# A change to a kernel

A Trainium2 kernel in Tile. Each change is traced through the code before it is run; then its result is given, and at the end why.

## The inputs

From the reference program:

~~~python
D_MODEL = 1024
BATCH = 1
SEQ = 256
DEPTH = 1
D_MIX = D_MODEL
D_A = D_MIX // 2
D_B = D_MIX - D_A
N_HEADS_A = 8
HEAD_DIM_A = D_A // N_HEADS_A
N_GROUPS_B = 8
GROUP_DIM_B = D_B // N_GROUPS_B
CHUNK = 128
CONV_WIDTH = 31
D_IN = 2 * D_A + 2 * D_B
D_FF = -(-8 * D_MODEL // (3 * 256)) * 256
N_MOD = 6
EPS = 1e-6
CHUNK_2 = 64
MIX_WIDTH = D_MODEL
POOL_WIDTH = MIX_WIDTH // 2
POOL_WINDOWS = (2, 4, 8, 16)
POOL_GROUP = POOL_WIDTH // len(POOL_WINDOWS)
ATTN_HEADS = 8
HEAD_DIM = (MIX_WIDTH - POOL_WIDTH) // ATTN_HEADS
ATTN_WIDTH = ATTN_HEADS * HEAD_DIM
IDX_HEADS = 8
IDX_DIM = 64
TOPK_MAX = 256
Q_BLOCK = 128
ROPE_THETA = 10000.0
MEM_TOKENS = 256
MEM_HEADS = 4
MEM_HEAD_DIM = 128
MEM_WIDTH = MEM_HEADS * MEM_HEAD_DIM
N_GROUPS = 4
EXPERTS_PER_GROUP = 8
EXPERT_FF = 256
TOP_K_EXPERTS = 2
OFF_POOL = 0
OFF_Q = OFF_POOL + POOL_WIDTH
OFF_K = OFF_Q + ATTN_WIDTH
OFF_V = OFF_K + ATTN_WIDTH
OFF_QI = OFF_V + ATTN_WIDTH
OFF_KI = OFF_QI + IDX_HEADS * IDX_DIM
def setup_inputs(seed=0):
    out = dict(first_inputs(seed))
    for name, value in second_inputs(seed + 1).items():
        if name != "x":
            out[name + "_2"] = value
    return out
def setup_inputs(seed=0):
    import zlib
    import numpy as np
    out = dict(_drawn_inputs(seed))
    spreads = {}
    factors = {'a_ln_g': 3.538,
     'a_ln_b': 6.143,
     'b_conv_b': 2.86,
     'b_gn_b': 3.435,
     'mix_norm_2': 3.475,
     'pool_scale_2': 3.772,
     'q_norm_2': 8.0,
     'k_norm_2': 8.0,
     'idx_k_norm_2': 3.271,
     'xattn_norm_2': 8.0,
     'mem_norm_2': 8.0,
     'xattn_q_norm_2': 8.0,
     'xattn_k_norm_2': 8.0,
     'ffn_norm_2': 3.016,
     'router_group_b_2': 3.31,
     'router_expert_b_2': 6.293}
    for name, (base, spread) in spreads.items():
        noise = np.random.default_rng([zlib.crc32(name.encode()), seed]).standard_normal(out[name].shape)
        drawn = base * np.exp(spread * noise) if base else spread * noise
        out[name] = __import__('jax').numpy.asarray(drawn.astype(out[name].dtype))
    for name, factor in factors.items():
        out[name] = (out[name] * factor).astype(out[name].dtype)
    return out
~~~

## The kernel

This version passes the check below. Parts that the changes do not touch are left out, as marked.

~~~python
import numpy as np
import concourse.bass as bass
import concourse.tile as tile
from concourse import mybir
F32 = mybir.dt.float32
F32R = mybir.dt.float32r
I32 = mybir.dt.int32
U32 = mybir.dt.uint32
AF = mybir.ActivationFunctionType
ALU = mybir.AluOpType
AX = mybir.AxisListType
T, D, DA, DF = 256, 1024, 512, 2816
KT = D // 128
# ... lines 14 to 18 left out
VEC = [
# ... lines 20 to 22 left out
    ("q_norm", 1), ("k_norm", 1), ("ik_norm", 1), ("xn", 8), ("mn", 8), ("xq_norm", 1),
    ("xk_norm", 1), ("fn", 8),
# ... lines 25 to 69 left out
def layout(v):
# ... lines 71 to 84 left out
    vec = {
# ... lines 86 to 94 left out
        "xn": cols(g["xattn_norm_2"]), "mn": cols(g["mem_norm_2"]),
        "xq_norm": cols(g["xattn_q_norm_2"]), "xk_norm": cols(g["xattn_k_norm_2"]),
# ... lines 97 to 109 left out
    one = lambda a: np.broadcast_to(np.asarray(a).reshape(1, -1), (128, np.asarray(a).size))
    for name, arg in PLAN:
# ... lines 112 to 142 left out
        elif name == "mk":
            full(rowk(wkv[:, 0:512]))
        elif name == "mv":
# ... lines 146 to 160 left out
    stream = np.concatenate([a.reshape(-1) for a in w])
    wr = np.concatenate([g["router_group_w_2"][0], g["router_expert_w_2"][0]], axis=1)
    br = one(np.concatenate([g["router_group_b_2"][0], g["router_expert_b_2"][0]]))
    out = {
        "xt": fm(g["x"][0]), "mt": fm(g["mem_2"][0]), "cv": cv, "cst": constants(), "cosin": rope_tables(),
        "stream": stream,
        "wr": wr.reshape(KT, 128, 36).transpose(1, 0, 2), "br": br,
        "pw": g["pool_w_2"][0].transpose(1, 0, 2),
    }
    return {k: np.ascontiguousarray(a) for k, a in out.items()}
def plan():
    p = [("mk", 0), ("mv", 0)] + [("ada", i) for i in range(4)]
    p += [("in_gv", 0), ("in_gv", 1), ("misc", 0), ("in_v", 0), ("in_u", 0)]
    p += [("out", 0), ("ada", 4), ("ada", 5), ("out", 1)]
    p += [("ada", i) for i in range(6, 10)]
    late = list(LATE)
    for j in range(NF):
        p.append(("fin", j))
        if j % 2 == 1 or j == NF - 1:
            p.append(("fout", j // 2))
        if j >= 2 and late:
            p.append(late.pop(0))
    p += [("in2", i) for i in range(5)] + [("in2v", 0)]
    p += [("out2", 0), ("out2", 1), ("wq", 0), ("wo", 0)]
    for q in range(8):
        p += [("gu", (q, s)) for s in range(4)] + [("dn", (q, s)) for s in range(2)]
    return p
LATE = [("ada", 10), ("ada", 11)] + [("adaf", i) for i in range(4)]
PLAN = plan()
RAW = ("mk", "mv")
SPLIT = ("in_gv", "in_v", "in_u", "mk", "mv", "out", "fin", "fout", "in2", "in2v", "out2", "wq", "wo")
def size(name, arg):
    return {("in2", 4): 1024, ("fout", 5): 2048, ("misc", 0): 3072}.get(
        (name, arg), CHW)
NREG = 11
CONV_PE = (3,)
SETS = {AF.Silu: 1, AF.Sigmoid: 2, AF.Gelu: 3, AF.Sqrt: 4, AF.Exp: 5}
SHADOW = np.empty((128, CHW), np.int8)
BASE = SHADOW.__array_interface__["data"][0]
class Buf:
    def __init__(self, pool, n, real=None):
        self.pool, self.n, self.real = pool, n, real
        self.slot, self.keep, self.constant = None, False, False
        self.reset()
    def reset(self):
        self.reads, self.writes, self.left = [], [], 0
        self.first = self.last = None
        self.end, self.since = 0.0, 0
class View:
    def __init__(self, buf, arr, steps=()):
        self.buf, self.arr, self.steps = buf, arr, steps
    @property
    def shape(self):
        return list(self.arr.shape)
    def _step(self, arr, *step):
        return View(self.buf, arr, self.steps + (step,))
    def __getitem__(self, i):
        return self._step(self.arr[i], "__getitem__", (i,), {})
    def unsqueeze(self, d):
        return self._step(np.expand_dims(self.arr, d), "unsqueeze", (d,), {})
# ... lines 221 to 280 left out
def cost(eng, name, args, kw):
# ... lines 282 to 287 left out
    if eng == "tensor":
        mv = kw["in_"] if name == "transpose" else kw["rhs"]
        n = 128 if name == "transpose" else mv.free()
        fast = any(s[0] == "bitcast" for s in mv.steps)
# ... lines 292 to 294 left out
    if eng == "scalar":
        c = (0.05 if src.buf.pool == "B" else 0.094) + n / 1.2e3
        c += 0.093 * sum(isinstance(kw.get(k), View) for k in ("scale", "bias", "accum_out"))
# ... lines 298 to 310 left out
class Recorder:
    READS = ("in_", "in0", "in1", "lhsT", "rhs", "identity", "scalar", "scalar1", "scalar2",
             "scale", "bias", "in_max", "in_values", "in_to_replace")
# ... lines 314 to 357 left out
    def access(self, op, view, write):
        b = view.buf
# ... lines 360 to 368 left out
        if b.slot is None and b.pool and b not in op.new:
# ... lines 370 to 372 left out
        e = view.extent()
        if b.pool == "B":
            e = (0, 128, 0, 512)
        full = write and (b.pool == "B" or view.free() == e[3] - e[2])
# ... lines 377 to 393 left out
    def plan(self, prio):
# ... lines 395 to 409 left out
        end, done = [0.0] * n, [False] * n
# ... lines 411 to 432 left out
        while len(order) < n:
# ... lines 434 to 457 left out
            for b in op.new:
                if b not in place:
                    free = slots[b.pool]
                    k = place[b] = min((s, i) for i, s in enumerate(free) if s is not None)[1]
# ... lines 462 to 542 left out
        for op, op.start, op.end in order:
# ... lines 544 to 578 left out
def _build(tc, a, out, dbg, ctx):
# ... lines 580 to 589 left out
    V, S, G, PE, SY = (Engine(rec, e) for e in ("vector", "scalar", "gpsimd", "tensor", "sync"))
    buf = rec.buf
    def view(reg, lo, *dims, dt=F32):
        return rec.part(reg, lo, *dims, dt=dt)
    def Reg():
        return buf("R", CHW)
    def fixed(n, name, dt=F32, constant=True):
        return rec.fixed(const.tile([128, n], dt, name=name), n, constant)
    def small(*dims):
        return buf("s", *dims)
    def show(name, ap):
        if dbg is not None and name in dbg:
            SY.dma_start(out=dbg[name], in_=ap)
    offs, o = {}, 0
    for p in PLAN:
        offs[p] = o
        o += 128 * size(*p)
    loads = {}
    def take(name, arg):
        if (name, arg) in loads:
            return loads.pop((name, arg))
        n = size(name, arg)
        r = Reg()
        o = offs[name, arg]
        SY.dma_start(out=r[:, 0:n],
                     in_=a["stream"][o:o + 128 * n].rearrange("(p n) -> p n", p=128))
        return r
    rx = Reg()
    xt = view(rx, 0, KT, T)
    km = view(rx, 2048, 4, T)
    vm = view(rx, 3072, 2, 512)
    mt = view(rx, 2048, KT, T)
    cv, cst = fixed(NV, "cv"), fixed(NC_, "cst")
    wr_, br = fixed(KT * 36, "wr"), fixed(36, "br")
    wr = Recorder.shaped(wr_, (KT, 36))
    SY.dma_start(out=cv, in_=a["cv"])
    SY.dma_start(out=cst[:, 0:129], in_=a["cst"][:, 0:129])
    SY.dma_start(out=xt, in_=a["xt"])
    for _ in range(2):
        rec.host(Reg())
    def ahead(*ps):
        for p in ps:
            loads[p] = take(*p)
    def col(name, j=0):
        o = VOFF[name] + j
        return cv[:, o:o + 1]
    def cs(name, lo=0, hi=None, rows=128):
        hi = dict(CST)[name] if hi is None else hi
        return cst[0:rows, COFF[name] + lo:COFF[name] + hi]
    ident = cs("ident")
    ones = fixed(128, "ones")
    G.memset(ones, 1.0)
    inv_d = fixed(1, "inv_d")
    G.memset(inv_d, 1.0 / D)
    inv_a = fixed(1, "inv_a")
    G.memset(inv_a, 1.0 / DA)
    inv_h = fixed(1, "inv_h")
    G.memset(inv_h, 1.0 / 128)
    eps = fixed(1, "eps")
    G.memset(eps, EPS)
    order = []
    for p in PLAN:
        if p[0] == "fin":
            j = p[1]
            order += [(p, k) for k in range(4)]
            if j:
                order += [(("fout", (j - 1) // 2), 2 * ((j - 1) % 2) + k) for k in range(2)]
# ... lines 657 to 661 left out
    def piece(name):
        p, k = order.pop(next(i for i, (p, _) in enumerate(order) if p[0] == name))
# ... lines 664 to 666 left out
        if name in RAW:
            return (src,)
        b = buf("P", 2, 1024, dt=F32R)
        S.activation(out=b[:, 0], in_=src, func=AF.Copy)
        V.tensor_tensor(out=b[:, 1], in0=src, in1=b[:, 0], op=ALU.subtract)
        return b[:, 0], b[:, 1]
    def bank():
        return buf("B", 512)
# ... lines 675 to 679 left out
    def mm(ps, ls, rs, start, stop):
        for i in range(len(ls)):
            for j in range(len(rs) - i):
                last = i == len(ls) - 1
                PE.matmul(out=ps, lhsT=ls[i], rhs=rs[j], start=start and i + j == 0,
# ... lines 685 to 687 left out
    def dense(name, act_):
        w = piece(name)
        ps = bank()[:, 0:T]
        for k in range(KT):
            mm(ps, at(w, slice(None), slice(128 * k, 128 * k + 128)), at(act_, slice(None), k),
               k == 0, k == KT - 1)
        return ps
    def dense4(name, act_):
        two = [bank(), bank()]
        ps = [b[:, T * i:T * i + T] for b in two for i in range(2)]
        for i in range(4):
            w = piece(name)
            for kk in range(2):
                k = 2 * i + kk
                for n in range(4):
                    c = slice(512 * kk + 128 * n, 512 * kk + 128 * n + 128)
                    mm(ps[n], at(w, slice(None), c), at(act_, slice(None), k),
                       k == 0 and n % 2 == 0, k == KT - 1)
        return ps
    def moving(name, act_):
        ps = [bank(), bank()]
        for i in range(4):
            w = piece(name)
            for kk in range(2):
                k = 2 * i + kk
                c = slice(512 * kk, 512 * kk + 512)
                for t in range(2):
                    mm(ps[t], at(act_, slice(None), k, slice(128 * t, 128 * t + 128)),
                       at(w, slice(None), c), k == 0, k == KT - 1)
        return ps
# ... lines 718 to 728 left out
    def pair(reg, kt=KT, lo=0):
        return (view(reg, lo, kt, T, dt=F32R), view(reg, lo + kt * T, kt, T, dt=F32R))
    def split(dst, k, src, scale=None, bias=None):
        ah, al = dst
        if scale is not None:
            S.activation(out=ah[:, k], in_=src, func=AF.Copy, scale=scale)
            V.scalar_tensor_tensor(out=al[:, k], in0=src, scalar=scale, in1=ah[:, k],
                                   op0=ALU.mult, op1=ALU.subtract)
        elif bias is not None:
            S.activation(out=ah[:, k], in_=src, func=AF.Identity, bias=bias)
            V.scalar_tensor_tensor(out=al[:, k], in0=src, scalar=bias, in1=ah[:, k],
                                   op0=ALU.add, op1=ALU.subtract)
        else:
            S.activation(out=ah[:, k], in_=src, func=AF.Copy)
# ... lines 743 to 745 left out
    def tb(nm="tb"):
        return buf("T", T)
    class Sums:
        def __init__(self):
            self.acc, self.n = [], 0
        def add(self, src):
            i = self.n % 2
            self.n += 1
            if self.n <= 2:
                self.acc.append(buf("T", T))
            acc = self.acc[i]
            if self.n <= 2:
                S.activation(out=acc, in_=src, func=AF.Square)
                return
            q = buf("T", T)
            S.activation(out=q, in_=src, func=AF.Square)
            (G, V)[i].tensor_tensor(out=acc, in0=acc, in1=q, op=ALU.add)
    def rstd(out_, in_):
        S.activation(out=out_, in_=in_, func=AF.Sqrt, bias=eps[0:in_.shape[0], 0:1])
        V.reciprocal(out=out_, in_=out_)
    def square(r):
        r2 = small(2)
        V.tensor_tensor(out=r2, in0=r, in1=r, op=ALU.mult)
        return r2
    def rstd_by(out_, in_, r, r2):
        shape = [128, 2, in_.shape[2]]
        V.tensor_tensor(out=out_, in0=in_, in1=r2[:].unsqueeze(2).to_broadcast(shape), op=ALU.mult)
        rstd(out_, out_)
        V.tensor_tensor(out=out_, in0=out_, in1=r[:].unsqueeze(2).to_broadcast(shape), op=ALU.mult)
    def norm_col(accs, inv):
        ps = bank()
        for t in range(2):
            for i, acc in enumerate(accs):
                PE.matmul(out=ps[:, t:t + 1], lhsT=acc[:, 128 * t:128 * t + 128], rhs=inv,
                          start=(i == 0), stop=(i == len(accs) - 1))
        r = small(2)
        rstd(r, ps[:, 0:2])
        return r
    def norm_bc(r):
        dg = buf("T", 2, 128)
        ps = bank()
        for t in range(2):
            V.tensor_scalar(out=dg[:, t], in0=ident, scalar1=r[:, t:t + 1], scalar2=None,
                            op0=ALU.mult)
            PE.matmul(out=ps[:, 128 * t:128 * t + 128], lhsT=ones, rhs=dg[:, t], start=True,
                      stop=True)
        return ps[:, 0:T]
    def head_cols(sqs, by=None):
        n = len(sqs)
        ps = bank()
        p3 = ps[:, 0:4 * n].rearrange("p (t g) -> p t g", t=2)
        for t in range(2):
            for j in range(n):
                PE.matmul(out=p3[:, t, 2 * j:2 * j + 2], lhsT=sqs[j][:, 128 * t:128 * t + 128],
                          rhs=cs("half"), start=True, stop=True)
        r = small(2, 2 * n)
        if by:
            rstd_by(r, p3, *by)
# ... lines 804 to 806 left out
    def head_rows(r):
        ps = bank()
        rt = tb("rt")[0:8]
        for t in range(2):
            PE.transpose(out=ps[0:8, 128 * t:128 * t + 128], in_=r[:, t, 0:8], identity=ident)
        S.activation(out=rt, in_=ps[0:8, 0:T], func=AF.Copy)
        return rt
    def head_bc(rt, j):
        ps = bank()[:, 0:T]
        PE.matmul(out=ps, lhsT=cs("sel", 128 * j, 128 * j + 128, rows=8), rhs=rt, start=True,
                  stop=True)
        return ps
    ca = fixed(KT, "ca")
    S.activation(out=ca, in_=cv[:, VOFF["c"]:VOFF["c"] + 8], func=AF.Silu)
    cond = fixed(64, "cond")
    def ada_cols(name, i, s, one):
        base = 4 * i + (48 if name == "adaf" else 0)
        p2 = bank()
        for b in range(4):
            PE.matmul(out=p2[:, b:b + 1], lhsT=s[:, 128 * b:128 * b + 128], rhs=one, start=True,
                      stop=True)
        V.tensor_tensor(out=cond[:, base:base + 4], in0=p2[:, 0:4],
                        in1=cv[:, VOFF["ada_b"] + base:VOFF["ada_b"] + base + 4], op=ALU.add)
    def ada_pe(name, i):
        reg = take(name, i)
        w = view(reg, 0, KT, 512)
        s = buf("U", 512)
        ps = bank()
        for k in range(KT):
            j = k % 4
            PE.matmul(out=ps[32 * j:32 * j + 32], lhsT=ca[:, k:k + 1].to_broadcast([128, 32]), rhs=w[:, k], start=(k < 4),
                      stop=(k >= 4), tile_position=(0, 32 * j), skip_group_check=True)
        S.activation(out=s, in_=ps, func=AF.Copy)
        ada_cols(name, i, s, cs("e4"))
    def ada_v(name, i):
        reg = take(name, i)
        w = view(reg, 0, KT, 512)
        s = buf("U", 512)
        for k in range(KT):
            if k == 0:
                V.tensor_scalar(out=s, in0=w[:, 0], scalar1=ca[:, 0:1], scalar2=None, op0=ALU.mult)
            else:
                V.scalar_tensor_tensor(out=s, in0=w[:, k], scalar=ca[:, k:k + 1], in1=s,
                                       op0=ALU.mult, op1=ALU.add)
        ada_cols(name, i, s, ones[:, 0:1])
    def cd(i, k):
        return cond[:, 8 * i + k:8 * i + k + 1]
    def gain(name, i, tag):
        t = fixed(KT, tag)
        V.scalar_tensor_tensor(out=t, in0=cond[:, 8 * i:8 * i + 8], scalar=1.0,
                               in1=cv[:, VOFF[name]:VOFF[name] + 8], op0=ALU.add, op1=ALU.mult)
        return t
    def modulated(dst, src, g, rbc, i):
        for k in range(KT):
            t = ta()
            V.scalar_tensor_tensor(out=t, in0=src[:, k], scalar=g[:, k:k + 1], in1=rbc,
                                   op0=ALU.mult, op1=ALU.mult)
            split(dst, k, t, bias=cd(i, k))
    def normed(dst, k0, src, n, g, rbc):
        for j in range(n):
            t = ta()
            V.scalar_tensor_tensor(out=t, in0=src[:, j], scalar=col(g, j), in1=rbc, op0=ALU.mult,
                                   op1=ALU.mult)
            split(dst, k0 + j, t)
    r1 = Reg()
    def diagonal(j):
        d = Reg()[:, 0:128 * TAPS].rearrange("p (i n) -> p i n", i=TAPS)
        o = VOFF["taps"] + j * TAPS
        V.tensor_tensor(out=d, in0=ident.unsqueeze(1).to_broadcast([128, TAPS, 128]),
                        in1=cv[:, o:o + TAPS].unsqueeze(2).to_broadcast([128, TAPS, 128]),
                        op=ALU.mult)
        return d
    sums = Sums()
    for k in range(KT):
        sums.add(xt[:, k])
    rb = buf("T", T)
    S.activation(out=rb, in_=norm_bc(norm_col(sums.acc, inv_d)), func=AF.Copy)
    rxr = Reg()
    xr = view(rxr, 0, KT, T)
    diag = {j: diagonal(j) for j in CONV_PE}
    for k in range(KT):
        V.tensor_tensor(out=xr[:, k], in0=xt[:, k], in1=rb, op=ALU.mult)
    for i in range(4):
        ada_pe("ada", i)
        if i == 1:
            ahead(("in_gv", 0))
    g1 = gain("norm1_g", 1, "g1")
    SY.dma_start(out=cst[:, 129:], in_=a["cst"][:, 129:])
    h = pair(Reg())
    for k in range(KT):
        t = ta()
        V.tensor_scalar(out=t, in0=xr[:, k], scalar1=g1[:, k:k + 1], scalar2=cd(0, k),
                        op0=ALU.mult, op1=ALU.add)
        split(h, k, t)
    ypad = view(r1, 0, 4, TAPS - 1 + T)
    yc = view(r1, 1144, 4, T)
    vt = view(r1, 2168, 2, 512)
    G.memset(ypad[:, :, 0:TAPS - 1], 0.0)
    def conv_pe(j):
        ps = bank()[:, 0:T]
        for i in range(TAPS):
            PE.matmul(out=ps, lhsT=diag[j][:, i], rhs=ypad[:, j, i:i + T], start=(i == 0),
                      stop=(i == TAPS - 1))
        S.activation(out=yc[:, j], in_=ps, func=AF.Identity, bias=col("conv_b", j))
    def conv(js):
        for i in range(TAPS):
            for j in js:
                o = VOFF["taps"] + j * TAPS + i
                w, src = cv[:, o:o + 1], ypad[:, j, i:i + T]
                if j == 0:
                    if i == 0:
                        S.activation(out=yc[:, j], in_=src, func=AF.Identity, scale=w,
                                     bias=col("conv_b", j))
                    else:
                        q = buf("T", T)
                        S.activation(out=q, in_=src, func=AF.Copy, scale=w)
                        G.tensor_tensor(out=yc[:, j], in0=yc[:, j], in1=q, op=ALU.add)
                elif i == 0:
                    V.tensor_scalar(out=yc[:, j], in0=src, scalar1=w, scalar2=col("conv_b", j),
                                    op0=ALU.mult, op1=ALU.add)
                else:
                    V.scalar_tensor_tensor(out=yc[:, j], in0=src, scalar=w, in1=yc[:, j],
                                           op0=ALU.mult, op1=ALU.add)
    def glu(ps, j, sg):
        V.scalar_tensor_tensor(out=ypad[:, j, TAPS - 1:], in0=ps, scalar=col("b_val", j), in1=sg,
                               op0=ALU.add, op1=ALU.mult)
    def gate(ps, j):
        t = tb("sg")
        S.activation(out=t, in_=ps, func=AF.Sigmoid, bias=col("b_gate", j))
        return t
    ps = dense4("in_gv", h)
# ... lines 938 to 942 left out
        ps = dense("in_gv", h)
# ... lines 944 to 948 left out
    rows, sp, bsb = view(r2, 0, 3, 512), view(r2, 1536, 8, 128), view(r2, 2560, 4, 128)
    ya = view(r2, 3072, 4, T)
    G.affine_select(out=sp, in_=sp, pattern=[[0, 8], [1, 128]], compare_op=ALU.is_ge, fill=0.0,
                    base=0, channel_multiplier=-1)
    def v_norm(ps):
        for t in range(2):
            V.tensor_tensor(out=vt[:, t], in0=ps[t], in1=rows[:, 0], op=ALU.add)
        for t in range(2):
            S.activation(out=vt[:, t], in_=vt[:, t], func=AF.Gelu)
        mv = small(2, 2)
        for t in range(2):
            s6 = small(6)
            V.bn_stats(out=s6, in_=vt[:, t])
            V.bn_aggr(out=mv[:, t], in_=s6)
        rv = small(2)
        S.activation(out=rv, in_=mv[:, :, 1], func=AF.Sqrt, bias=eps[:, 0:1])
        V.reciprocal(out=rv, in_=rv)
        for t in range(2):
            V.tensor_scalar(out=vt[:, t], in0=vt[:, t], scalar1=mv[:, t, 0:1],
# ... lines 968 to 970 left out
        for t in range(2):
            V.tensor_tensor(out=vt[:, t], in0=vt[:, t], in1=rows[:, 2], op=ALU.add)
    v_norm(moving("in_v", h))
    for j in range(4):
        ps = dense("in_u", h)
        S.activation(out=ya[:, j], in_=ps, func=AF.Gelu, bias=col("b_u", j))
    suma = Sums()
    y = pair(Reg())
    def mix():
        for j in range(4):
            p2 = bank()
            for t in range(2):
                for e in range(2):
                    hh = 2 * j + e
                    PE.matmul(out=p2[64 * e:64 * e + 64, 128 * t:128 * t + 128],
# ... lines 986 to 988 left out
            V.tensor_tensor(out=mb.rearrange("p (t s) -> p t s", t=2),
                            in0=p2[:, 0:T].rearrange("p (t s) -> p t s", t=2),
                            in1=bsb[:, j].unsqueeze(1).to_broadcast([128, 2, 128]), op=ALU.add)
            V.tensor_tensor(out=ya[:, j], in0=mb, in1=ya[:, j], op=ALU.mult)
            suma.add(ya[:, j])
        show("ya", ya)
        bc = norm_bc(norm_col(suma.acc, inv_a))
        normed(y, 0, ya, 4, "on_a", bc)
    mix()
    sumb = Sums()
    def gn():
        sq4 = view(r1, 0, 4, T)
        for j in range(4):
            ps = bank()[:, 0:T]
            PE.matmul(out=ps, lhsT=cs("blk"), rhs=yc[:, j], start=True, stop=True)
            V.tensor_tensor(out=yc[:, j], in0=yc[:, j], in1=ps, op=ALU.subtract)
            S.activation(out=sq4[:, j], in_=yc[:, j], func=AF.Square)
        r = head_cols([sq4[:, j] for j in range(4)])
        rt = head_rows(r)
        for j in range(4):
            bc = head_bc(rt, j)
            V.scalar_tensor_tensor(out=yc[:, j], in0=yc[:, j], scalar=col("gn_g", j), in1=bc,
                                   op0=ALU.mult, op1=ALU.mult)
            S.activation(out=yc[:, j], in_=yc[:, j], func=AF.Silu, bias=col("gn_b", j))
            sumb.add(yc[:, j])
        show("yb", yc)
        normed(y, 4, yc, 4, "on_b", norm_bc(norm_col(sumb.acc, inv_a)))
# ... lines 1016 to 1022 left out
    def residual(gate):
        sq = Sums()
        def fin(n):
            if gate is None:
                V.tensor_tensor(out=xt[:, n], in0=ac[n], in1=xt[:, n], op=ALU.add)
            else:
                V.scalar_tensor_tensor(out=xt[:, n], in0=ac[n], scalar=cd(gate, n),
                                       in1=xt[:, n], op0=ALU.mult, op1=ALU.add)
            sq.add(xt[:, n])
        return sq, fin
# ... lines 1033 to 1035 left out
    rbc = norm_bc(norm_col(sq2.acc, inv_d))
    rb = buf("T", T)
    S.activation(out=rb, in_=rbc, func=AF.Copy)
# ... lines 1039 to 1041 left out
    h = pair(Reg())
    modulated(h, xt, g2, rb, 3)
    rhid = Reg()
# ... lines 1045 to 1047 left out
    hids = [(view(rhid, 2048 * i, 2, T, dt=F32R), view(rhid, 2048 * i + 512, 2, T, dt=F32R))
            for i in range(2)]
    def hidden(j, ps):
        for i in range(2):
            sg = tb("sg")
# ... lines 1053 to 1055 left out
    for j in range(NF):
        ps = dense4("fin", h)
# ... lines 1058 to 1065 left out
    rbf = norm_bc(norm_col(sqf.acc, inv_d))
    rb = buf("T", T)
    S.activation(out=rb, in_=rbf, func=AF.Copy)
    sqx = Sums()
    h = pair(Reg())
    for k in range(KT):
        t = ta()
        V.scalar_tensor_tensor(out=t, in0=xt[:, k], scalar=gf[:, k:k + 1], in1=rb, op0=ALU.mult,
                               op1=ALU.mult)
        S.activation(out=xt[:, k], in_=t, func=AF.Identity, bias=cd(6, k))
        split(h, k, xt[:, k], scale=col("mix_norm", k))
        sqx.add(xt[:, k])
    show("xf", xt)
    ri_ = Reg()
    zk, kd, ki = (view(ri_, 256 * i, T) for i in range(3))
    zq, qi = view(ri_, 768, 4, T), view(ri_, 1792, 4, T)
    NK = (128, 256)
    score = [view(ri_, 2816, 128), view(ri_, 2944, 256)]
    cosin = view(ri_, 3200, 2, T)
    SY.dma_start(out=cosin, in_=a["cosin"].rearrange("p (a n) -> p a n", a=2))
    rqk = Reg()
    qn, kn, vt = view(rqk, 0, 4, T), view(rqk, 1024, 4, T), view(rqk, 2048, 2, 512)
    sq4 = view(rqk, 3072, 4, T)
    rb = buf("T", T)
    rmx = norm_col(sqx.acc, inv_d)
    rmx = (rmx, square(rmx))
    S.activation(out=rb, in_=norm_bc(rmx[0]), func=AF.Copy)
    def rope(dst, src):
        ps = bank()[:, 0:T]
        PE.matmul(out=ps, lhsT=cs("perm"), rhs=src, start=True, stop=True)
        t = ta("rp")
        G.tensor_tensor(out=dst, in0=src, in1=cosin[:, 0], op=ALU.mult)
        V.tensor_tensor(out=t, in0=ps, in1=cosin[:, 1], op=ALU.mult)
        V.tensor_tensor(out=dst, in0=dst, in1=t, op=ALU.add)
    def unscaled(ps, dst):
        V.tensor_tensor(out=dst, in0=ps, in1=rb, op=ALU.mult)
    wi = small(2, 8)
    def key_index():
        q = tb("sq")
        S.activation(out=q, in_=zk, func=AF.Square)
        pd = bank()[:, 0:T]
        PE.matmul(out=pd, lhsT=cs("dup"), rhs=zk, start=True, stop=True)
        S.activation(out=kd, in_=pd, func=AF.Copy, scale=col("ik_norm"))
        ps = bank()
        for t in range(2):
            PE.matmul(out=ps[:, 8 * t:8 * t + 8], lhsT=zk[:, 128 * t:128 * t + 128],
                      rhs=cs("ident", 64, 72), start=True, stop=True)
        V.scalar_tensor_tensor(out=wi, in0=ps[:, 0:16].rearrange("p (t h) -> p t h", t=2),
                               scalar=(64.0 ** -0.5) * (8.0 ** -0.5),
                               in1=rmx[1][:].unsqueeze(2).to_broadcast([128, 2, 8]), op0=ALU.mult,
                               op1=ALU.mult)
        hc = head_cols([q], rmx)
        V.tensor_tensor(out=kd, in0=kd, in1=norm_bc(hc[:, :, 0]), op=ALU.mult)
        rope(ki, kd)
    LOW, MARK, NEG = -3.0e38, -3.3e38, -1.0e30
    def query_index():
# ... lines 1122 to 1125 left out
        for j in range(4):
            for t in range(2):
                two = [bank(), bank()]
                for e in range(2):
                    PE.matmul(out=two[e][:, 0:NK[t]],
                              lhsT=qi[64 * e:64 * e + 64, j, 128 * t:128 * t + 128],
                              rhs=ki[64 * e:64 * e + 64, 0:NK[t]], start=True, stop=True)
                for e in range(2):
# ... lines 1134 to 1139 left out
                    else:
                        V.scalar_tensor_tensor(out=score[t], in0=rl, scalar=wi[:, t, hh:hh + 1],
                                               in1=score[t], op0=ALU.mult, op1=ALU.add)
        for t in range(2):
            n = NK[t]
            V.memset(score[t][0:64, n - 64:n], LOW)
        show("score", score[1])
        for i in range(8):
            for t in range(2):
                b8 = small(8)
                V.max(out=b8, in_=score[t])
                V.match_replace(out=score[t], in_to_replace=b8, in_values=score[t], imm_value=MARK)
        for t in range(2):
            V.tensor_scalar(out=score[t], in0=score[t], scalar1=MARK, scalar2=NEG,
                            op0=ALU.not_equal, op1=ALU.mult)
    ps = dense4("in2", h)
    S.activation(out=zk, in_=ps[0], func=AF.Copy)
    for j in range(3):
        S.activation(out=zq[:, j], in_=ps[1 + j], func=AF.Copy)
    key_index()
    S.activation(out=zq[:, 3], in_=dense("in2", h), func=AF.Copy)
    query_index()
    def heads(dst, j, ps, g):
        z = tb("z")
        S.activation(out=z, in_=ps, func=AF.Copy, scale=col(g))
        S.activation(out=sq4[:, j], in_=ps, func=AF.Square)
        rope(dst[:, j], z)
    for j in range(4):
        heads(qn, j, dense("in2", h), "q_norm")
    rq = head_cols([sq4[:, j] for j in range(4)], rmx)
    V.tensor_scalar(out=rq, in0=rq, scalar1=64.0 ** -0.5, scalar2=None, op0=ALU.mult)
    SY.dma_start(out=mt, in_=a["mt"])
    ahead(("mk", 0))
    for j in range(4):
        heads(kn, j, dense("in2", h), "k_norm")
    def key_norm():
        rk = head_cols([sq4[:, j] for j in range(4)], rmx)
        rt = head_rows(rk)
        for j in range(4):
            V.tensor_tensor(out=kn[:, j], in0=kn[:, j], in1=head_bc(rt, j), op=ALU.mult)
        show("kn", kn)
    def memory():
        hm = (view(Reg(), 0, KT, T),)
        for k in range(KT):
            S.activation(out=hm[0][:, k], in_=mt[:, k], func=AF.Copy, scale=col("mn", k))
        sums = Sums()
        for k in range(KT):
            sums.add(mt[:, k])
        rmem = norm_col(sums.acc, inv_d)
        rmem2 = square(rmem)
        def k_norm_mem(j, ps):
            q = tb("sq")
            S.activation(out=q, in_=ps, func=AF.Square)
            S.activation(out=km[:, j], in_=ps, func=AF.Copy, scale=col("xk_norm"))
            p2 = bank()
            for t in range(2):
                PE.matmul(out=p2[:, t:t + 1], lhsT=q[:, 128 * t:128 * t + 128], rhs=inv_h, start=True,
                          stop=True)
            rk = small(2, 1)
            rstd_by(rk, p2[:, 0:2].unsqueeze(2), rmem, rmem2)
            V.tensor_tensor(out=km[:, j], in0=km[:, j], in1=norm_bc(rk[:, :, 0]), op=ALU.mult)
        for j, ps in enumerate(dense4("mk", hm)):
            k_norm_mem(j, ps)
        ps = moving("mv", hm)
        for t in range(2):
            S.activation(out=vm[:, t], in_=ps[t], func=AF.Copy, scale=rmem[:, t:t + 1])
    ry = Reg()
    y = pair(ry)
    lga, lgb = Reg(), Reg()
    pw = view(lgb, 2048, 4, 128)
    SY.dma_start(out=pw, in_=a["pw"])
    lg = [view(lga, 0, 8, 128), view(lga, 1024, 8, 256)]
    pt = [view(lga, 3072, 8, 128), view(lgb, 0, 8, 256)]
    def pool(j, ps):
        u = tb("u")
        unscaled(ps, u)
        win = 2 << j
        cur, step = u, 1
        while step < win:
            nx = ta("pl")
            S.activation(out=nx[:, 0:step], in_=cur[:, 0:step], func=AF.Copy)
            V.tensor_tensor(out=nx[:, step:T], in0=cur[:, step:T], in1=cur[:, 0:T - step],
                            op=ALU.add)
            cur, step = nx, 2 * step
        mx = tb("mx")
        V.scalar_tensor_tensor(out=mx[:, 16:T], in0=cur[:, 16:T], scalar=1.0 / win,
                               in1=u[:, 16:T], op0=ALU.mult, op1=ALU.subtract)
        V.tensor_tensor(out=mx[:, 0:16], in0=cur[:, 0:16], in1=cs("rec", 16 * j, 16 * j + 16),
                        op=ALU.mult)
        V.tensor_tensor(out=mx[:, 0:16], in0=mx[:, 0:16], in1=u[:, 0:16], op=ALU.subtract)
        p2 = bank()[:, 0:T]
        PE.matmul(out=p2, lhsT=pw[:, j], rhs=mx, start=True, stop=True)
        yp = ta("yp")
        S.activation(out=yp, in_=p2, func=AF.Copy, scale=col("pool_scale", j))
        split(y, j, yp)
    def attend():
        for j in range(4):
            for t in range(2):
                n = NK[t]
                two = [bank(), bank()]
                for e in range(2):
                    PE.matmul(out=two[e][:, 0:n],
                              lhsT=qn[64 * e:64 * e + 64, j, 128 * t:128 * t + 128],
                              rhs=kn[64 * e:64 * e + 64, j, 0:n], start=True, stop=True)
                for e in range(2):
                    hh = 2 * j + e
                    V.scalar_tensor_tensor(out=lg[t][:, hh], in0=two[e][:, 0:n],
                                           scalar=rq[:, t, hh:hh + 1], in1=score[t],
                                           op0=ALU.mult, op1=ALU.add)
        sums = []
        for t in range(2):
            mxn = small(8)
            V.reduce_max(out=mxn, in_=lg[t], axis=AX.X)
            V.tensor_scalar(out=mxn, in0=mxn, scalar1=-1.0, scalar2=None, op0=ALU.mult)
            sume = small(8)
            sums.append(sume)
# ... lines 1256 to 1258 left out
        return sums
    def attended(sums):
        for t in range(2):
            V.reciprocal(out=sums[t], in_=sums[t])
            for hh in range(8):
                dg = ta("dg")[:, 0:128]
                V.tensor_scalar(out=dg, in0=ident, scalar1=sums[t][:, hh:hh + 1], scalar2=None,
                                op0=ALU.mult)
                ps = bank()
                for s in range(t + 1):
                    PE.matmul(out=ps[:, 128 * s:128 * s + 128],
                              lhsT=lg[t][:, hh, 128 * s:128 * s + 128], rhs=dg, start=True,
                              stop=True)
                (S.copy if hh % 2 else V.tensor_copy)(out=pt[t][:, hh], in_=ps[:, 0:NK[t]])
        for j in range(4):
            ps = bank()[:, 0:T]
            for t in range(2):
                for s in range(t + 1):
                    for e in range(2):
                        hh = 2 * j + e
                        PE.matmul(out=ps[64 * e:64 * e + 64, 128 * t:128 * t + 128],
                                  lhsT=vt[:, s, 64 * hh:64 * hh + 64],
                                  rhs=pt[t][:, hh, 128 * s:128 * s + 128],
                                  start=(s == 0), stop=(s == t), skip_group_check=True)
            split(y, 4 + j, ps)
    key_norm()
    sums = attend()
    for j in range(4):
        pool(j, dense("in2", h))
    ps = moving("in2v", h)
    for t in range(2):
        S.activation(out=vt[:, t], in_=ps[t], func=AF.Copy, scale=rmx[0][:, t:t + 1])
    SY.dma_start(out=wr, in_=a["wr"])
    SY.dma_start(out=br, in_=a["br"])
    memory()
    attended(sums)
    ac = Accum()
    sq4_, fin = residual(None)
    accum("out2", ac, y, range(4), first=True)
    accum("out2", ac, y, range(4, 8), last=True, fin=fin)
    show("x3", xt)
    rh, rc1, rc2 = Reg(), Reg(), Reg()
    h, om = pair(rh), pair(rh, 4)
    qm = view(rc1, 0, 4, T)
    lm = [view(rc2, 1024 * t, 4, T) for t in range(2)]
    pm = view(rc2, 2048, 4, 2, T)
    for k in range(KT):
        split(h, k, xt[:, k], scale=col("xn", k))
    rx_ = norm_col(sq4_.acc, inv_d)
    ps = dense4("wq", h)
    pr = bank()
    for j in range(4):
        S.activation(out=qm[:, j], in_=ps[j], func=AF.Copy, scale=col("xq_norm"))
        q = tb("sq")
        S.activation(out=q, in_=ps[j], func=AF.Square)
        for t in range(2):
            PE.matmul(out=pr[:, 4 * t + j:4 * t + j + 1], lhsT=q[:, 128 * t:128 * t + 128],
                      rhs=inv_h, start=True, stop=True)
    rmq = small(2, 4)
    rstd_by(rmq, pr[:, 0:8].rearrange("p (t j) -> p t j", t=2), rx_, square(rx_))
    V.tensor_scalar(out=rmq, in0=rmq, scalar1=128.0 ** -0.5, scalar2=None, op0=ALU.mult)
    units = [(i, t) for i in range(2) for t in range(2)]
    sume = small(2, 4)
    for i, t in units:
        ps = bank()
        for jj in range(2):
            j = 2 * i + jj
            PE.matmul(out=ps[:, T * jj:T * jj + T], lhsT=qm[:, j, 128 * t:128 * t + 128],
                      rhs=km[:, j], start=True, stop=True)
        mxn = small(2)
        V.reduce_max(out=mxn, in_=ps.rearrange("p (j m) -> p j m", j=2), axis=AX.X)
        V.scalar_tensor_tensor(out=mxn, in0=mxn, scalar=-1.0, in1=rmq[:, t, 2 * i:2 * i + 2],
                               op0=ALU.mult, op1=ALU.mult)
        for jj in range(2):
            j = 2 * i + jj
            S.activation(out=lm[t][:, j], in_=ps[:, T * jj:T * jj + T], func=AF.Exp,
                         bias=mxn[:, jj:jj + 1], scale=rmq[:, t, j:j + 1],
                         accum_out=sume[:, t, j:j + 1])
    for i, t in units:
        V.reciprocal(out=sume[:, t, 2 * i:2 * i + 2], in_=sume[:, t, 2 * i:2 * i + 2])
        for jj in range(2):
# ... lines 1340 to 1343 left out
            ps = bank()
            for s in range(2):
                PE.matmul(out=ps[:, 128 * s:128 * s + 128], lhsT=lm[t][:, j, 128 * s:128 * s + 128],
# ... lines 1347 to 1350 left out
        if t == 1:
            for j in (2 * i, 2 * i + 1):
                ps = bank()[:, 0:T]
                for s in range(2):
                    PE.matmul(out=ps, lhsT=vm[:, s, 128 * j:128 * j + 128], rhs=pm[:, j, s],
# ... lines 1356 to 1361 left out
    hg = view(rx, 2048, KT, T)
    rd1 = Reg()
    ht = view(rd1, 0, 2, D)
    yes = [view(rd1, 2048 + 1024 * i, D) for i in range(2)]
    lgt = Recorder.shaped(fixed(80, "lgt", constant=False), (2, 40))
    G.memset(lgt, LOW)
    for k in range(KT):
        (V.tensor_scalar if k % 2 else G.tensor_scalar)(
            out=hg[:, k], in0=xt[:, k], scalar1=col("fn", k), scalar2=None, op0=ALU.mult)
    rf = norm_col(sq5.acc, inv_d)
    ps = bank()
    for t in range(2):
        for k in range(KT):
            PE.matmul(out=ps[:, 64 * t:64 * t + 36], lhsT=hg[:, k, 128 * t:128 * t + 128],
                      rhs=wr[:, k], start=(k == 0), stop=(k == KT - 1))
        V.scalar_tensor_tensor(out=lgt[:, t, 0:4], in0=ps[:, 64 * t:64 * t + 4],
                               scalar=rf[:, t:t + 1], in1=br[:, 0:4], op0=ALU.mult, op1=ALU.add)
        V.scalar_tensor_tensor(out=lgt[:, t, 8:40], in0=ps[:, 64 * t + 4:64 * t + 36],
                               scalar=rf[:, t:t + 1], in1=br[:, 4:36], op0=ALU.mult, op1=ALU.add)
    for t in range(2):
        for i in range(2):
            ps = bank()
            for kk in range(4):
                PE.transpose(out=ps[:, 128 * kk:128 * kk + 128],
                             in_=hg[:, 4 * i + kk, 128 * t:128 * t + 128], identity=ident)
            S.activation(out=ht[:, t, 512 * i:512 * i + 512], in_=ps, func=AF.Copy,
                         scale=rf[:, t:t + 1])
# ... lines 1389 to 1395 left out
        V.max(out=m8[:, t], in_=lgt[:, t, 0:8])
    V.tensor_scalar(out=ng[:, :, 0:1], in0=m8[:, :, 0:1], scalar1=-1.0, scalar2=None, op0=ALU.mult)
    for t in range(2):
        V.max_index(out=i8[:, t], in_max=m8[:, t], in_values=lgt[:, t, 0:8])
        S.activation(out=ex[:, t], in_=lgt[:, t, 0:4], func=AF.Exp, bias=ng[:, t, 0:1],
                     accum_out=ng[:, t, 1:2])
    V.tensor_copy(out=gi[:, :, 0:1], in_=i8[:, :, 0:1])
    for t in range(2):
        V.tensor_scalar(out=g4[:, t], in0=cs("iota", 0, 4), scalar1=gi[:, t, 0:1], scalar2=None,
                        op0=ALU.is_equal)
    for g in range(4):
        for t in range(2):
# ... lines 1408 to 1411 left out
            else:
                V.scalar_tensor_tensor(out=ei[:, t], in0=src, scalar=g4[:, t, g:g + 1],
                                       in1=ei[:, t], op0=ALU.mult, op1=ALU.add)
    for t in range(2):
        V.max(out=e8[:, t], in_=ei[:, t])
    V.tensor_tensor(out=ng[:, :, 2:3], in0=e8[:, :, 1:2], in1=e8[:, :, 0:1], op=ALU.subtract)
    S.activation(out=ng[:, :, 2:3], in_=ng[:, :, 2:3], func=AF.Exp)
    for t in range(2):
        V.max_index(out=j8[:, t], in_max=e8[:, t], in_values=ei[:, t])
    V.tensor_copy(out=gi[:, :, 1:3], in_=j8[:, :, 0:2])
    V.tensor_scalar(out=gi[:, :, 3:4], in0=gi[:, :, 0:1], scalar1=8.0, scalar2=None, op0=ALU.mult)
    V.tensor_tensor(out=gi[:, :, 1:3], in0=gi[:, :, 1:3],
                    in1=gi[:, :, 3:4].to_broadcast([128, 2, 2]), op=ALU.add)
    for t in range(2):
        V.tensor_scalar(out=am[:, t], in0=cs("iota"), scalar1=gi[:, t, 1:2], scalar2=None,
                        op0=ALU.is_equal)
        V.tensor_scalar(out=a2[:, t], in0=cs("iota"), scalar1=gi[:, t, 2:3], scalar2=None,
                        op0=ALU.is_equal)
    asum = st_(32, "asum")
    V.tensor_tensor(out=asum, in0=am, in1=a2, op=ALU.add)
    pp = bank()
    PE.matmul(out=pp[:, 0:32], lhsT=cs("triu"), rhs=asum[:, 0], start=True, stop=True)
    PE.matmul(out=pp[:, 32:64], lhsT=ones, rhs=asum[:, 0], start=True, stop=False)
    PE.matmul(out=pp[:, 32:64], lhsT=cs("triu"), rhs=asum[:, 1], start=False, stop=True)
    PE.matmul(out=pp[:, 64:96], lhsT=ones, rhs=asum[:, 0], start=True, stop=False)
    PE.matmul(out=pp[:, 64:96], lhsT=ones, rhs=asum[:, 1], start=False, stop=True)
    V.tensor_scalar(out=asum, in0=asum, scalar1=-4096.0, scalar2=4096.0, op0=ALU.mult, op1=ALU.add)
    V.tensor_tensor(out=pos, in0=asum, in1=pp[:, 0:64].rearrange("p (t e) -> p t e", t=2),
                    op=ALU.add)
    slot_ = fixed(32, "slot", constant=False)
    V.tensor_copy(out=slot_, in_=cs("iota"))
    def places(q):
        s8 = buf("U", 2, 8, CAP)
        for t in range(2):
            V.tensor_tensor(out=s8[:, t], in0=slot_[:].unsqueeze(1).to_broadcast([128, 8, CAP]),
                            in1=pos[:, t, 4 * q:4 * q + 8].unsqueeze(2).to_broadcast(
# ... lines 1448 to 1450 left out
    V.tensor_scalar(out=ng[:, :, 3:4], in0=ng[:, :, 2:3], scalar1=1.0, scalar2=None, op0=ALU.add)
    V.tensor_tensor(out=ng[:, :, 3:4], in0=ng[:, :, 3:4], in1=ng[:, :, 1:2], op=ALU.mult)
    V.reciprocal(out=pw_[:, :, 0:1], in_=ng[:, :, 3:4])
    V.tensor_tensor(out=pw_[:, :, 1:2], in0=pw_[:, :, 0:1], in1=ng[:, :, 2:3], op=ALU.mult)
    for t in range(2):
        V.tensor_scalar(out=wt[:, t], in0=am[:, t], scalar1=pw_[:, t, 0:1], scalar2=None,
                        op0=ALU.mult)
        V.scalar_tensor_tensor(out=wt[:, t], in0=a2[:, t], scalar=pw_[:, t, 1:2], in1=wt[:, t],
                               op0=ALU.mult, op1=ALU.add)
    mc = small(1)
    V.reduce_max(out=mc, in_=pp[:, 64:96], axis=AX.X)
    rd = small(8)
    rs_ = small(1)
    V.tensor_scalar(out=rd, in0=cs("thr"), scalar1=mc[:, 0:1], scalar2=None, op0=ALU.is_lt)
    V.tensor_reduce(out=rs_, in_=rd, axis=AX.X, op=ALU.add)
    nr = fixed(1, "nr", I32, False)
    V.tensor_copy(out=nr, in_=rs_)
    show("wt", wt)
    show("pos", pos)
    def gather(xg, s8):
        for k in range(KT):
            ps = bank()[:, 0:T]
            for t in range(2):
                PE.matmul(out=ps, lhsT=ht[:, t, 128 * k:128 * k + 128],
# ... lines 1475 to 1477 left out
    def combine(q, ye, sw, ac, fin=None):
        for n in range(8):
            PE.matmul(out=ac[n], lhsT=ye[:, 128 * n:128 * n + 128], rhs=sw,
# ... lines 1481 to 1483 left out
    def experts(ac, s8):
        last = None
        rd2 = Reg()
        xgs = [view(rd2, 2048 * i, KT, T) for i in range(2)]
        for q in range(8):
            if q % 2 == 0:
# ... lines 1490 to 1493 left out
                for t in range(2):
                    V.tensor_tensor(out=w8[:, t], in0=s8[:, t],
                                    in1=wt[:, t, 4 * q:4 * q + 8].unsqueeze(2).to_broadcast(
# ... lines 1497 to 1499 left out
            pg = bank()
            for s in range(4):
                reg = take("gu", (q, s))
                w = view(reg, 0, 4, 2, 512)
                for kk in range(2):
                    k = 2 * s + kk
                    for e in range(4):
                        o_ = 128 * (q % 2) + 32 * e
                        PE.matmul(out=pg[32 * e:32 * e + 32], lhsT=xg[:, k, o_:o_ + 32],
                                  rhs=w[:, e, kk], start=(k == 0), stop=(k == KT - 1),
# ... lines 1510 to 1513 left out
            sw = tb("sw")
            ps = bank()
            for t in range(2):
                PE.transpose(out=ps[:, 128 * t:128 * t + 128],
# ... lines 1518 to 1522 left out
            ps = bank()
            hT = tb("hT")
            for f in range(2):
                PE.transpose(out=ps[:, 128 * f:128 * f + 128], in_=hid[:, 128 * f:128 * f + 128],
                             identity=ident)
            V.tensor_copy(out=hT, in_=ps[:, 0:256])
            pd = [bank(), bank()]
            for f in range(2):
                reg = take("dn", (q, f))
                w = view(reg, 0, 4, D)
                for i in range(2):
                    for e in range(4):
                        PE.matmul(out=pd[i][32 * e:32 * e + 32],
# ... lines 1536 to 1542 left out
        def fin(n):
            V.tensor_tensor(out=xt[:, n], in0=ac[n], in1=xt[:, n], op=ALU.add)
            if n % 2:
                SY.dma_start(out=out[:, n - 1:n + 1], in_=xt[:, n - 1:n + 1])
# ... lines 1547 to 1553 left out
    with tc.For_i(1, rounds, 1):
        V.tensor_scalar(out=slot_, in0=slot_, scalar1=float(CAP), scalar2=None, op0=ALU.add)
        experts(Accum(), None)
        rec.flush()
def kernel(**inputs):
# ... lines 1559 to 1566 left out
    out = nc.dram_tensor("out_0_dram", (128, KT, T), F32, kind="ExternalOutput").ap()
# ... lines 1568 to 1572 left out
~~~

## The check

Each version is built for the chip and then run in the instruction-level simulator with its race detector on. The run must end, and the outputs must be finite and agree with the reference within bounds. A version can fail by a data race, a semaphore race, a deadlock, NaN or inf, wrong values, a read of memory that it has not written, or a refusal by the build. The simulator fills memory that was never written with NaN and refuses most reads of bytes that still belong to an earlier tile. Tile gives a tile its slot at its first write; tiles of one tag take their slots in the order in which the code first writes them, while other ready work may be reordered; a deadlock over slots is found when the kernel is built.

## Change 1, to the kernel above

~~~diff
--- before.py
+++ after.py
@@ -187,7 +187,7 @@
     return p
 LATE = [("ada", 10), ("ada", 11)] + [("adaf", i) for i in range(4)]
 PLAN = plan()
-RAW = ("mk", "mv")
+RAW = ("mk",)
 SPLIT = ("in_gv", "in_v", "in_u", "mk", "mv", "out", "fin", "fout", "in2", "in2v", "out2", "wq", "wo")
 def size(name, arg):
     return {("in2", 4): 1024, ("fout", 5): 2048, ("misc", 0): 3072}.get(
~~~

### Trace

1. The diff has one hunk. `RAW = ("mk", "mv")` becomes `RAW = ("mk",)`. It touches what `piece("mv")` returns: tag `P` buffers of shape [2, 1024] in `F32R`, extra ScalarE and VectorE work, and the operands of `moving("mv", hm)`, which fills two PSUM banks. No stream layout, size, plan entry or semaphore is edited by hand.

2. Who reads `RAW`? In the printed lines only `piece`: `if name in RAW: return (src,)`. For "mk" nothing alters. For "mv" control now falls through to `b = buf("P", 2, 1024, dt=F32R)`, then `S.activation(out=b[:, 0], in_=src, func=AF.Copy)`, then `V.tensor_tensor(out=b[:, 1], in0=src, in1=b[:, 0], op=ALU.subtract)`. The return is a pair. The lines that form `src` are left out.

3. Is anything of `b` read before it is written? `b[:, 0]` is written over its 1024 columns by ScalarE, then `b[:, 1]` over 1024 columns by VectorE, which reads `b[:, 0]`. `moving` reads `c = slice(512 * kk, 512 * kk + 512)`, so columns 0 to 511 and 512 to 1023. All bytes have a writer, and Tile orders the engines. This closes.

4. Is there room and order for `P`? Every other split weight uses the same tag and shape, so the slot size stays. Four more `P` tiles come, one for each of `range(4)` in `moving`. Each is written, read by its matmuls and released before a later one needs the slot; no tile of this loop is held across the loop. No growth in SBUF and no cycle shows. Both instructions are the same forms as for "in2v", with legal SBUF operands.

5. What meets the new pair in `mm`? `memory` has `hm = (view(Reg(), 0, KT, T),)`. The default is `dt=F32`, so `hm` is a one-element tuple of plain float32, filled by `S.activation(out=hm[0][:, k], in_=mt[:, k], func=AF.Copy, scale=col("mn", k))`. `moving` calls `mm(ps[t], at(act_, ...), at(w, ...), ...)`: `ls` has length 1 and F32, `rs` has length 2 and F32R. The body of `at` is left out; the call shape says it indexes each member.

6. First trip, piece 0, kk = 0, t = 0: `len(ls)` = 1, `len(rs)` = 2, so i = 0 and j = 0, 1. At j = 0, `PE.matmul(out=ps, lhsT=ls[i], rhs=rs[j], ...)` gets `lhsT` of 128 x 128 in F32 and `rhs` of 128 x 512 in F32R, with start true. At j = 1 start is false. A middle trip, k = 4, repeats the pair with start false. The last, k = 7, ends the accumulation. The count is 8 x 2 x 2 = 32 matmuls, every one mixing the two dtypes.

7. Does another matmul of this kernel mix them? For `dense4("in2", h)` and `moving("in2v", h)`, `h = pair(Reg())` is F32R on both members and the weight is F32R too. For "mk", `hm` is F32 and `src` is returned unsplit, where the passing version also fed "mv". Small matmuls such as `lhsT=acc[...], rhs=inv` are F32 with F32. So "mv" is the first place with F32 against F32R. The two are distinct modes of the array: `cost` keeps a `fast` path by the moving operand's bitcast. One matmul instruction would have to load float32 weights and stream float32r data. The Trainium skill does not say whether such a pair is legal; a builder check that float32 operands match is the natural place for a stop.

8. Is there a second fault in the group flags? `last = i == len(ls) - 1` is true for i = 0 with both j = 0 and j = 1. At k = 7 the first of the two may already carry stop, and the second accumulates after it; the stop argument is left out. On the chip stop has no effect, as the Trainium skill's PSUM page states for `last_mm`, so the sum itself would be right: `hm` times high part plus `hm` times low part. This adds no wrong value.

9. The arithmetic would be within bounds if the mixture were taken, and no race, unwritten read or slot cycle appears. The riskiest new access is the mixed `PE.matmul` in step 6, reached on every build while instructions are created. The forecast is a refusal of that operand pair by the build.

Verdict before the run: the build refuses it (chance of passing: 11 in 100).

### Result

The version was refused by the build.

~~~text
AssertionError: matmul: lhsT has dtype dt.float32 and rhs dt.float32r; when either input is float32 or float32r both must have the same dtype (the compiler back end fails NEFF generation with NCC_IBIR034 "Mixing of 32-bit and non-32-bit Matmult inputs not supported"); tensor_copy one operand into a tile of the other's dtype
  line 578, in build: _build(tc, a, out, dbg, ctx)
  line 1552, in _build: rec.flush()
  line 547, in flush: self.issue(op)
  line 567, in issue: return getattr(getattr(self.nc, op.eng), op.name)(
~~~

## Trying a fix

Steps 6 and 7 found it: `lhsT` in dt.float32 is `hm`, `rhs` in dt.float32r the split "mv" piece. "mv" needs a float32r pair of `hm`, while raw "mk" keeps float32. Splitting inside `hm`'s own register needs no extra one; float32 `P` tiles would hollow out the split.

~~~diff
--- before.py
+++ after.py
@@ -1180,5 +1180,6 @@
         show("kn", kn)
     def memory():
-        hm = (view(Reg(), 0, KT, T),)
+        rm = Reg()
+        hm = (view(rm, 0, KT, T),)
         for k in range(KT):
             S.activation(out=hm[0][:, k], in_=mt[:, k], func=AF.Copy, scale=col("mn", k))
@@ -1201,5 +1202,8 @@
         for j, ps in enumerate(dense4("mk", hm)):
             k_norm_mem(j, ps)
-        ps = moving("mv", hm)
+        hp = (view(rm, 2048, KT, T, dt=F32R), view(rm, 0, KT, T, dt=F32R))
+        for k in range(KT):
+            split(hp, k, hm[0][:, k])
+        ps = moving("mv", hp)
         for t in range(2):
             S.activation(out=vm[:, t], in_=ps[t], func=AF.Copy, scale=rmem[:, t:t + 1])
~~~

Both operands of the "mv" matmuls become float32r, as for "in2v". The high part takes the unused columns 2048 to 4095; the low part replaces `hm` in place, element for element, and must wait for the "mk" matmuls that read it. No register is added. Risks are that in-place write through a second dtype view, the left-out line of `split`, and a small precision loss from three products; all look minor. Chance of passing: 85 in 100.

The patched version was refused by the build.

~~~text
DOES NOT COMPILE: [INTERNAL_ERROR] [NCC_INLA001] Unhandled exception with message: === BIR verification failed ===
Reason: Instruction output is consumed by FP32r matmult I-4422 but is not rounded to FP32r
Instruction: I-3217
Opcode: Activation
Instruction Source: (Activation: I-3217)Source Kernel "kernel:"File "kernel.py",line 567
Output index: 0
Argument AP:
Access Pattern: [[4096,128],[1,256]]
Offset: 0
Memory Location: {R8_8_3216}@SB<0,179136>(128x16384)#Internal DebugInfo: <R8_8_3216||[128, 4096]>
[cut]
~~~

### A second try, on top of the first

The dtype assertion is gone: the cause held, but the patch fell short and brought a new fault. The message, cut at its end, says that Activation I-3217 writes [[4096,128],[1,256]] at offset 0 of `R8_8_3216` unrounded, while FP32r matmult I-4422 consumes that output. The write fits `hm[0][:, 0]`: 256 float32 columns at offset 0. The first try put `hp`'s low part over those columns, so float32r matmuls read where an unrounded write also lies; the later rounding in place evidently does not satisfy the verifier. Columns 2048 to 4095 were never written in float32. The repair needs a pair whose tile has rounded writers only. `pair(Reg())` supplies one, as for every other activation; `hm` stays float32 for "mk". One float32r member alone would lose the low part.

~~~diff
--- before.py
+++ after.py
@@ -1180,6 +1180,5 @@
         show("kn", kn)
     def memory():
-        rm = Reg()
-        hm = (view(rm, 0, KT, T),)
+        hm = (view(Reg(), 0, KT, T),)
         for k in range(KT):
             S.activation(out=hm[0][:, k], in_=mt[:, k], func=AF.Copy, scale=col("mn", k))
@@ -1202,5 +1201,5 @@
         for j, ps in enumerate(dense4("mk", hm)):
             k_norm_mem(j, ps)
-        hp = (view(rm, 2048, KT, T, dt=F32R), view(rm, 0, KT, T, dt=F32R))
+        hp = pair(Reg())
         for k in range(KT):
             split(hp, k, hm[0][:, k])
~~~

Every write to the new pair goes through an F32R view, as for `h` before "in2v", so the verifier should find only rounded outputs. The new risk is one more register beside `rx`, `ri_`, `rqk`, `ry`, `lga`, `lgb` and `hm`: eight of `NREG = 11` at most by these names, besides the two given to `rec.host`, with the weights in the rest. What `rec.host` holds is left out. `hm` is released after the split, so no slot cycle shows. Chance of passing: 84 in 100.

The patched version passed the check.

The run confirms that a register with rounded writers only satisfies the build, and that the race and value checks pass; the patched version was not run on a chip. It cures both faults and keeps the "mv" split, for one more register and 48 matmuls instead of 32. "As for every other activation" is false: `hids` are views of `rhid`. The low part's writer in `split` is left out, so its rounding was a guess. Splitting "mk" too, with `hm = pair(Reg())`, is another possible place, which was not built.

## Why change 1 failed

The first rule comes from the build's assertion: when either matmul input is float32 or float32r, both must have the same dtype. Before the change, `return (src,)` kept the "mv" weight in float32 like `hm`, so the pair never met. The recorder holds the operation until `rec.flush()`, where `self.issue(op)` creates the instruction and the assertion fires.

The second rule comes from the back end's verifier, as the message puts it for an Activation: an output that a float32r matmul consumes must be rounded to float32r by the Activation that writes it. An unrounded write to the same columns was refused although a float32r write followed it in the code. A separate register, which no float32 write touches, meets both rules.

On a chip. The build refuses this version, so no program exists and nothing reaches a chip.

The trace in hindsight. Steps 5 and 6 decided it: a one-member F32 `hm` meets a two-member F32R weight, 8 x 2 x 2 = 32 mixed matmuls, which recounts correctly. Step 7 rested on a guess for the rule itself, "a builder check that float32 operands match is the natural place for a stop"; the message settles it. Steps 2, 5 and 8 leaned on left-out lines for `src`, `at` and the stop argument. The doubt about stop in step 8 was set aside as harmless; in the patched version both tuples have two members, so `last` is true for only the final one of the three products. The rounding rule that the first try met lay outside the trace, since the failing version never fed `hm` to a float32r matmul as float32r.

To carry over. When a change switches one matmul operand between a raw float32 tile and a float32r split pair, follow the other operand to its allocation and compare the dtypes, since the build demands equality if either is float32 or float32r. If that operand is split as well, give the pair a register that no unrounded instruction writes.
